# A change to a kernel

A Trainium2 kernel in raw Bass. Each change is traced through the code before it is run; then its result is given, and at the end why.

## The inputs

From the reference program:

~~~python
D_MODEL = 1024
BATCH = 1
SEQ = 512
DEPTH = 1
CHUNK = 64
N_META = 16
PAD = CHUNK - N_META
A_KDIM = 128
A_HEADS = D_MODEL // A_KDIM
A_FDIM = A_HEADS * A_KDIM
A_WIDTH = D_MODEL // 2
A_VDIM = A_WIDTH // A_HEADS
POOL_WINDOWS = (2, 4, 8, 16)
B_GROUPS = 4
B_WIDTH = D_MODEL // 2
B_GDIM = B_WIDTH // B_GROUPS
N_BRANCH = 2
SPLITS = (A_FDIM, 2 * A_FDIM, 2 * A_FDIM + A_WIDTH, 2 * A_FDIM + 2 * A_WIDTH,
          2 * A_FDIM + 2 * A_WIDTH + B_WIDTH, 2 * A_FDIM + 2 * A_WIDTH + B_WIDTH + D_MODEL)
IN_COLS = 2 * A_FDIM + 2 * A_WIDTH + B_WIDTH + N_BRANCH * D_MODEL
D_FF = ((8 * D_MODEL // 3 + 127) // 128) * 128
CONV_W = 3
EPS = 1e-6
DEPTH_2 = 2
HEAD_DIM = 64
N_Q_HEADS = 12
N_KV_HEADS_A = 4
N_MEM_HEADS = 4
N_MEM = 256
MIX_WIDTH = (N_Q_HEADS + N_MEM_HEADS) * HEAD_DIM
W_IN_A = (N_Q_HEADS + 2 * N_KV_HEADS_A + N_MEM_HEADS) * HEAD_DIM
W_IN_B = (3 * N_Q_HEADS + N_MEM_HEADS) * HEAD_DIM
WINDOW = 128
BLOCK = 128
GRID_W = 64
NA_ROWS_MAX = 8
NA_COLS = 16
def setup_inputs(seed=0):
    out = dict(first_inputs(seed))
    for name, value in second_inputs(seed + 1).items():
        if name != "x":
            out[name + "_2"] = value
    return out
def setup_inputs(seed=0):
    import zlib
    import numpy as np
    out = dict(_drawn_inputs(seed))
    spreads = {}
    factors = {'b_f': 8.0,
     'head_norm_g': 2.733,
     'conv_b': 8.0,
     'norm_mix_2': 6.479,
     'norm_ffn_2': 2.726,
     'norm_mem_2': 8.0,
     'norm_final_2': 2.875,
     'sink_a_2': 4.831}
    for name, (base, spread) in spreads.items():
        noise = np.random.default_rng([zlib.crc32(name.encode()), seed]).standard_normal(out[name].shape)
        drawn = base * np.exp(spread * noise) if base else spread * noise
        out[name] = __import__('jax').numpy.asarray(drawn.astype(out[name].dtype))
    for name, factor in factors.items():
        out[name] = (out[name] * factor).astype(out[name].dtype)
    return out
~~~

## The kernel

This version passes the check below. Parts that the changes do not touch are left out, as marked.

~~~python
from contextlib import ExitStack
import concourse.bass as bass
from concourse import mybir
from concourse.alu_op_type import AluOpType as ALU
ACT = mybir.ActivationFunctionType
AX = mybir.AxisListType
F32 = mybir.dt.float32
F32R = mybir.dt.float32r
U8 = mybir.dt.uint8
P = 128
D = 1024
KD = D // P
SEQ = 512
META = 16
T1 = META + SEQ
HALF = T1 // 2
EPS = 1e-6
HEADS = D // P
VD = 64
WIDTH = D // 2
LEVELS = 7
CHUNKS = SEQ // P
PADC = 16
# ... lines 24 to 27 left out
HD = 64
QH = 12
KVA = 4
MH = 4
AH = QH + MH
# ... lines 33 to 36 left out
SLOT = FH * P
UNIT = KD * P
def columns():
    at, n = {}, 0
    for name, width in (("lb0", 8), ("lb1", 8), ("norm1", 8), ("b_f", 8), ("head_g", 4), ("pool_scale", 4),
                        ("norm2", 8), ("conv_w", 3 * FT), ("conv_b", FT), ("final_g", 8), ("mix_g", 16),
                        ("ffn_g", 16), ("mem_g", 8), ("out_g", 8), ("sink", QH)):
        at[name] = n
# ... lines 45 to 48 left out
    at, n = {}, 0
    for name, width in (("ident", P), ("ones", P), ("pair_ones", P), ("restart", T1), ("first_counts", 64),
                        ("eps", 1), ("slopes", QH)):
        at[name] = n
# ... lines 53 to 55 left out
def build(nc, t):
    pc, cc = columns(), constant_columns()
    ctx = ExitStack()
    with ctx:
# ... lines 60 to 62 left out
        def sb(at, name, shape, dt=F32):
            size = 1 if dt == U8 else 4
            for n in shape[1:]:
                size *= n
            x = nc.alloc_sbuf_tensor_at(name, shape, dt, offset=at[0])
            at[0] += (size + 31) // 32 * 32
            return x
# ... lines 70 to 77 left out
        w_hi = [sb(fixed, f"w_hi{i}", [P, SLOT], F32R) for i in range(2)]
        w_lo = [sb(fixed, f"w_lo{i}", [P, SLOT], F32R) for i in range(2)]
        H = sb(fixed, "H", [P, KD, T1])
        z_hi = sb(fixed, "z_hi", [P, KD, T1], F32R)
        z_lo = sb(fixed, "z_lo", [P, KD, T1], F32R)
        region = fixed[0]
        at = [region]
        x_rows = sb(at, "x_rows", [P, CHUNKS, D])
        meta_rows = sb(at, "meta_rows", [META, D])
        at = [region]
        qf = sb(at, "qf", [P, 2 * HEADS, T1])
        gates = sb(at, "gates", [P, 2 * KD, T1])
        og = sb(at, "og", [P, 4, T1])
        pin = sb(at, "pin", [P, 4, PADC + T1])
        V = sb(at, "V", [P, CHUNKS, WIDTH])
        V0 = sb(at, "V0", [META, WIDTH])
        scratch = at[0]
        at = [scratch]
        sq = [sb(at, f"sq{i}", [P, T1]) for i in range(2)]
        acc = sb(at, "acc", [P, T1])
        rstd = sb(at, "rstd", [P, T1])
        sig = sb(at, "sig", [P, T1])
        z_now = [sq[0], sq[1], rstd, sig]
        row_scale = rstd
        mask_rows = nc.alloc_sbuf_tensor_at("mask_rows", [P, LEVELS * P], F32, offset=at[0])
        pool_a = sb(at, "pool_a", [P, PADC + T1])
        pool_b = sb(at, "pool_b", [P, PADC + T1])
        at = [scratch + 5 * 4 * T1]
# ... lines 106 to 112 stand in the diff
        g_hi = sb(at, "g_hi", [P, FH, T1], F32R)
        g_lo = sb(at, "g_lo", [P, FH, T1], F32R)
        ub = sb(at, "ub", [P, 4 + SEQ])
# ... lines 116 to 126 left out
        at = [scratch + 5 * 4 * T1]
# ... lines 128 to 136 left out
        at = [region]
# ... lines 138 to 141 left out
        at[0] = max(at[0], memory_end)
# ... lines 143 to 145 left out
        at = [fixed[0] - 2 * 4 * KD * T1]
        ls = [sb(at, f"ls{i}", [P, 4, 3 * P]) for i in range(3)]
        bias += [sb(at, f"bias{i}", [P, GRID_R * (48 + 32 + 32)]) for i in range(1, 3)]
        pts = [sb(at, f"pts{i}", [P, 3 * P]) for i in range(2)]
# ... lines 150 to 155 stand in the diff
        A = sb(at, "A", [P, T1])
        qe = sb(at, "qe", [P, SEQ])
# ... lines 158 to 163 stand in the diff
        dec = sb(at, "dec", [P, 4])
        vh = sb(at, "vh", [P, CHUNKS, VD])
        vh0 = sb(at, "vh0", [META, VD])
        spare = sb(at, "spare", [P, 1])
        pool_w = sb(at, "pool_w", [P, 4, P])
        ps = [ctx.enter_context(nc.psum_tensor(f"ps{i}", [P, 2, 512], F32)) for i in range(4)]
        def out528(i):
            return ps[i][:, :, 0:HALF]
        def two(x):
            return x.rearrange("p (b n) -> p b n", b=2)
# ... lines 174 to 180 left out
        def halves(x, l):
            h = 2 ** l
            lo = 0 if l <= 3 else META
            v = x[:, lo:T1].rearrange("p (n s h) -> p n s h", s=2, h=h)
            return v[:, :, 0, :], v[:, :, 1, :], v[:, :, 0, h - 1:h].to_broadcast([P, (T1 - lo) // (2 * h), h])
        def right_halves(x, l):
            return x.rearrange("p (n s h) -> p n s h", s=2, h=2 ** l)[:, :, 1, :]
        def chunked(x, n):
            return x.rearrange("p (c t) -> p c t", c=n)
        x_loaded, const_loaded, late_loaded = [sem("x_loaded0"), sem("x_loaded1")], sem("const_loaded"), sem("late")
        w_loaded = [sem("w_loaded0"), sem("w_loaded1")]
        hi_done = sem("hi_done")
        lo_done = sem("lo_done")
        used = sem("used")
        ps_free = [sem(f"ps_free{i}") for i in range(2)]
# ... lines 196 to 201 left out
        og_sig = sem("og_sig")
        vs = stage("v", "act", "dve")
        pools = stage("pool", "step", "ready", "sum", "free")
        mx = stage("mx", "ln", "scan", "sub", "exp", "mul_r", "mul_l", "k", "kd_sub", "kd_exp", "kd", "qe_exp",
                   "qe", "turn", "score_read", "kdt", "meta", "states", "vh", "o", "o_read")
        oas = stage("oa", "sq", "inv", "scaled", "z", "hi", "lo", "last_lo", "pin_lo", "sum")
# ... lines 208 to 237 left out
        mem_loaded, mem_step, mem_turned = sem("mem_loaded"), sem("mem_step"), sem("mem_turned")
# ... lines 239 to 252 left out
        for l in range(2):
            STREAM += [(f"qk{l}", (10, 14)[l], UNIT), (f"v{l}", (2, 8)[l], (UNIT, 2 * 384)[l]),
                       (f"out{l}", 8, UNIT)]
            for half in "ab":
                STREAM += [(f"up{l}_{half}", 2 * FH, UNIT), (f"down{l}_{half}", 8, SLOT)]
        UNITS, WIDTHS = {}, []
        for name, count, width in STREAM:
# ... lines 260 to 266 stand in the diff
                              [(f"qk{l}", (5, 7)[l], (5, 7)[l]), (f"out{l}", 4, 4)]
                              + [(f"{w}{l}_{h}", c, c) for h in "ab" for w, c in (("up", FH), ("down", 4))]]):
            FREED[name] = so_far
            so_far = (so_far[0] + a, so_far[1] + b)
        POOL_HEADS, NORM_HEADS = (0, 1, 2, 4), (3, 5, 7)
        def x_of(h, l):
            return X[(LEVELS * h + l) % 3]
# ... lines 274 to 324 left out
        def cols(w, c0, kt=KD, k0=0, width=P):
            return w[k0 * P:(k0 + kt) * P, bass.ds(c0, width)].rearrange("(k p) c -> p k c", p=P)
        def turn_of(level):
            return level + 1 if level <= 3 else level + 3
        @block.sync
        def _(sp):
            for c in range(CHUNKS):
# ... lines 332 to 335 left out
                sp.dma_start(x_rows[:, c, :], t["x"][0, c * P:(c + 1) * P, :]).then_inc(x_loaded[c // 2], 16)
            def load(n, s, src, kt=KD, width=P):
                sp.wait_ge(lo_done, n + 1)
# ... lines 339 to 345 left out
            sp.dma_start(mask_rows[:, :], t["level_masks"]).then_inc(late_loaded, 16)
            sp.dma_start(pool_w[:, :, :], t["w_pool"][0].rearrange("g c d -> c g d")).then_inc(late_loaded, 16)
# ... lines 348 to 359 left out
            for name, w in (("branch", w_branch), ("out", t["w_out"][0])):
                with sp.Fori(0, 4) as i:
                    n = UNITS[name] + 2 * i
                    load(n, 0, cols(w, i * (2 * P)))
# ... lines 364 to 370 stand in the diff
                    with sp.Fori(0, FH) as j:
                        n = UNITS[f"up{tag}_{half}"] + 2 * j
                        load(n, 0, cols(w_up, j * P + b * FH * P))
                        load(n + 1, 1, cols(w_up, j * P + (DFF + b * FH * P)))
                    with sp.Fori(0, 4) as i:
                        n = UNITS[f"down{tag}_{half}"] + 2 * i
# ... lines 377 to 386 left out
            def bias_load(h, r):
                sp.wait_ge(*atts[1].at("bias", h - 2))
# ... lines 389 to 393 left out
            for l in range(2):
# ... lines 395 to 406 left out
                n, kt, width = UNITS[f"v{l}"], (4, 2)[l], (KVA * HD, 384)[l]
# ... lines 408 to 425 left out
        def _(pool):
# ... lines 427 to 462 left out
            def head(h):
                pool.wait_ge(mx["k"], h + 1)
                for l in range(LEVELS):
                    left, _, _ = halves(x_of(h, l)[:, :], l)
                    kleft, _, _ = halves(kk[:, :], l)
# ... lines 468 to 532 left out
        def _(act):
            def split_hi(n, s, width=UNIT):
                act.wait_ge(w_loaded[s], (n - s) * 8 + 16)
                act.wait_ge(used, n + 1)
                act.activation(w_hi[s][:, 0:width], raw[s][:, 0:width], ACT.Copy).then_inc(hi_done, 1)
# ... lines 538 to 568 left out
            for k in range(KD):
                act.wait_ge(*n1.at("z", k + 1))
                act.activation(z_hi[:, k, :], z_now[k % 4][:, :], ACT.Copy).then_inc(n1["hi"], 1)
            n = UNITS["qf"]
            def qf_step(h):
                split_hi(n + 2 * h + 2, 0)
                act.wait_ge(used, n + 2 * h + 3)
                act.activation(two(sig[:, :]), out528(0), ACT.Sigmoid).then_inc(qs["sig"], 1)
                split_hi(n + 2 * h + 3, 1)
                act.wait_ge(used, n + 2 * h + 4)
                act.activation(two(qf[:, 2 * h + 1, :]), out528(1), ACT.Sigmoid, bias=vec("b_f", h))\
                   .then_inc(ps_free[1], 1)
            with act.Fori(0, HEADS) as h:
                qf_step(h)
            def logarithms(h):
                act.wait_ge(mx["scan"], h + 1)
                act.activation(lf[:, :], qf[:, 2 * h + 1, :], ACT.Ln, scale=lbc[:, 1, h:h + 1],
                               bias=lbc[:, 0, h:h + 1]).then_inc(mx["ln"], 1)
            n = UNITS["v"]
            split_hi(n + 2, 0)
            act.wait_ge(lb_step, 10)
            act.wait_ge(ps_free[1], FREED["v"][1] + 1)
            logarithms(0)
# ... lines 592 to 599 stand in the diff
                for s in range(2):
# ... lines 601 to 623 stand in the diff
                act.activation(qe[:, :], A[:, META:], ACT.Exp).then_inc(mx["qe_exp"], 1)
                act.activation(dec[:, 0:3], A[:, META + P - 1:META + 3 * P:P], ACT.Exp).then_inc(mx["qe_exp"], 1)
                if h and h % 2 == 0:
# ... lines 627 to 635 stand in the diff
                    act.activation(two(pin[:, g, PADC:]), out528(0), ACT.Identity, scale=vec("pool_scale", g))\
# ... lines 637 to 649 stand in the diff
                    split_hi(n + 2 * h + 3, 1)
            def taken(p):
                act.wait_ge(mx["o"], 2 * p + 3)
                act.activation(qf[:, 4 * p, META:], ps[3][:, 0, :], ACT.Copy).then_inc(mx["o_read"], 1)
                act.activation(qf[:, 4 * p, 0:META], ps[3][:, 1, 96:96 + META], ACT.Copy).then_inc(mx["o_read"], 1)
            def squared(p):
                act.wait_ge(mx["o_read"], 2 * p + 3)
                act.activation(qf[:, 4 * p + 1, :], qf[:, 4 * p, :], ACT.Square).then_inc(oas["sq"], 1)
            def inverse(p, i):
                act.wait_ge(oas["sum"], p + 1)
                act.activation(two(qf[:, 4 * p + 2, :]), out528(i), ACT.Ln, scale=1.0 / VD, bias=eps)\
                   .then_inc(pools["free"], 1)
                act.wait_ge(pools["free"], (4, 6, 7, 8)[p])
                act.activation(qf[:, 4 * p + 2, :], qf[:, 4 * p + 2, :], ACT.Exp, scale=-0.5).then_inc(oas["inv"], 1)
# ... lines 664 to 682 stand in the diff
                    act.activation(gates[:, HEADS + m, :], gates[:, HEADS + m, :], ACT.Sigmoid)\
                       .then_inc(brs["sig"], 1)
                    split_hi(n + m + 2, s)
                    act.wait_ge(brs["mixed"], m + 3)
                    act.activation(mix_hi[:, m, :], zt[s][:, :], ACT.Copy).then_inc(brs["hi"], 1)
            def residual_squares(name, tokens, sems, g=None, g2=None, order=None):
                n, freed = UNITS[name], FREED[name]
                def one(m, s, width):
                    if sems:
                        act.wait_ge(ps_free[s], freed[s] + 2 + m // 2)
                        hi, x, square = z_hi[:, m, 0:tokens], h_tile(tokens, m), sq[s][:, 0:tokens]
                        if order:
                            z, x, square = (ur, vr)[s][:, 0:tokens], natural(x), blocked(square)
                            if m >= 2:
                                act.wait_ge(*sems.at("z_lo", m - 1))
                            act.activation(blocked(z), x, ACT.Identity, scale=g(m)).then_inc(sems["z"], 1)
                            act.wait_ge(*sems.at("z", m + 1))
                            act.activation(hi, z, ACT.Copy).then_inc(sems["z_hi"], 1)
                        elif g:
                            act.activation(hi, x, ACT.Identity, scale=g(m)).then_inc(sems["z_hi"], 1)
# ... lines 703 to 791 left out
            def layer(l):
# ... lines 793 to 843 left out
                def copy(h, memory, b):
                    _, width = span(memory, b)
# ... lines 846 to 848 left out
                def step(h, r, n_, g):
                    mid, back = 1 <= n_ <= AH, 2 <= n_ < AH + 2
# ... lines 851 to 885 left out
        def _(dve):
            def split_lo(n, s, width=UNIT):
                dve.wait_ge(hi_done, n + 1)
                dve.tensor_tensor(w_lo[s][:, 0:width], raw[s][:, 0:width], w_hi[s][:, 0:width].bitcast(F32),
                                  ALU.subtract).then_inc(lo_done, 1)
# ... lines 891 to 960 left out
            for k in range(KD):
# ... lines 962 to 965 left out
                if k % 2:
                    dve.wait_ge(*n1.at("hi", k))
                    dve.tensor_tensor(z_lo[:, k - 1, :], z_now[(k - 1) % 4][:, :], z_hi[:, k - 1, :].bitcast(F32),
                                      ALU.subtract).then_inc(n1["even"], 1)
            n = UNITS["qf"]
            with dve.Fori(0, HEADS) as h:
                split_lo(n + 2 * h + 2, 0)
                dve.wait_ge(qs["sig"], h + 1)
                dve.tensor_tensor(two(qf[:, 2 * h, :]), out528(0), two(sig[:, :]), ALU.mult).then_inc(ps_free[0], 1)
                split_lo(n + 2 * h + 3, 1)
            def scan(h):
                dve.wait_ge(mx["ln"], h + 1)
                dve.tensor_tensor_scan(A[:, :], restart, lf[:, :], 0.0, ALU.mult, ALU.add).then_inc(mx["scan"], 1)
            def keys(h):
                if h:
                    dve.wait_ge(mx["mul_l"], LEVELS * h)
# ... lines 982 to 986 left out
            split_lo(n + 2, 0)
            split_lo(n + 3, 1)
            scan(0)
# ... lines 990 to 1023 stand in the diff
                    dve.wait_ge(mx["exp"], h * LEVELS + l + 1)
                    dve.tensor_tensor(right, right, qright, ALU.mult).then_inc(mx["mul_r"], 1)
                def take(h, l):
                    tt = turn_of(l)
                    dve.wait_ge(mx["turn"], 10 * h + tt + 2)
                    dve.wait_ge(mx["score_read"], 9 * h + (l + 3 if l <= 3 else l + 4))
# ... lines 1030 to 1032 left out
                    dve.copy_predicated(taken, mask.to_broadcast([P, 4, P // (2 * w), w]),
                                        ps[2][:, tt % 2, 0:SEQ // 2].rearrange("p (c n h) -> p c n h", c=4, h=w))\
                       .then_inc(mx["score_read"], 1)
                s0 = ps[3][0:META, 1, :]
                def take_meta(l):
# ... lines 1038 to 1055 stand in the diff
                    split_lo(n + 2 * h + 1, 1)
                dve.wait_ge(mx["qe_exp"], 2 * h + 1)
                dve.tensor_tensor(qe[:, :], qe[:, :], qf[:, 2 * h, META:], ALU.mult).then_inc(mx["qe"], 1)
                dve.wait_ge(mx["o"], h + 1)
                dve.wait_ge(mx["turn"], 10 * h + 2)
                dve.tensor_tensor(chunked(sc[:, :], 4), chunked(ps[2][:, 0, :], 4),
                                  ident.rearrange("p (c t) -> p c t", c=1).to_broadcast([P, 4, P]), ALU.mult)\
                   .then_inc(mx["score_read"], 1)
# ... lines 1064 to 1067 left out
                sub(h, 4)
                mul_right(3)
                split_lo(n + 2 * h + 2, 0)
                take(h, 2)
                sub(h, 5)
# ... lines 1073 to 1078 stand in the diff
                sub(h, 6)
                take_meta(1)
                mul_right(5)
                take_meta(2)
                dve.wait_ge(mx["turn"], 10 * h + 8)
# ... lines 1084 to 1086 left out
                for c in range(1, 4):
# ... lines 1088 to 1090 left out
                    x.then_inc(mx["states"] if c < 3 else mx["score_read"], 1)
                take(h, 4)
                mul_right(6)
                if h + 1 < HEADS:
                    dve.wait_ge(mx["sub"], (h + 1) * LEVELS)
                    scan(h + 1)
                    keys(h + 1)
                    dve.wait_ge(mx["scan"], h + 3)
# ... lines 1099 to 1104 left out
            def scaled_pair(p):
                tile = qf[:, 4 * p, :]
                dve.wait_ge(oas["inv"], p + 1)
                dve.scalar_tensor_tensor(tile, tile, vec("head_g", p), qf[:, 4 * p + 2, :],
                                         ALU.mult, ALU.mult).then_inc(oas["scaled"], 1)
                dve.wait_ge(oas["scaled"], p + 1)
# ... lines 1111 to 1120 stand in the diff
            dve.tensor_tensor(z_lo[:, 3, :], qf[:, 12, :], z_hi[:, 3, :].bitcast(F32), ALU.subtract)\
               .then_inc(oas["last_lo"], 1)
            n = UNITS["branch"]
            with dve.Fori(0, 4) as i:
                for s in range(2):
                    m = 2 * i + s
                    dve.wait_ge(used, n + m + 3)
                    dve.wait_ge(brs["sig"], 2 * m + 2)
# ... lines 1129 to 1136 left out
            def residual(name, tokens, sems, g=None, twice=False, order_in=None, order_out=None):
                n, freed = UNITS[name], FREED[name]
                if sems:
                    dve.memset(acc[:, 0:tokens], 0.0).then_inc(sems["acc"], 1)
                    if twice:
                        dve.memset(sig[:, 0:tokens], 0.0).then_inc(sems["acc"], 1)
                def add(m, s, i):
                    dve.wait_ge(used, n + m + 3)
# ... lines 1145 to 1155 left out
                if sems:
                    for m in range(8):
                        s = m % 2
                        add(m, s, m // 2)
                        if g:
                            lo, hi = z_lo[:, m, 0:tokens], z_hi[:, m, 0:tokens].bitcast(F32)
                            dve.wait_ge(ps_free[s], freed[s] + 2 + m // 2)
                            dve.wait_ge(*sems.at("z_hi", m + 1))
                            if order_out:
                                dve.tensor_tensor(lo, (ur, vr)[s][:, 0:tokens], hi, ALU.subtract)\
                                   .then_inc(sems["z_lo"], 1)
                            else:
                                dve.scalar_tensor_tensor(lo, h_tile(tokens, m), g(m), hi, ALU.mult, ALU.subtract)\
                                   .then_inc(sems["z_lo"], 1)
# ... lines 1170 to 1288 left out
            def layer(l):
# ... lines 1290 to 1352 left out
                def copy(h, memory, b):
                    _, width = span(memory, b)
# ... lines 1355 to 1412 left out
                for k in range(KD):
                    dve.wait_ge(*s.at("hi", k + 1))
                    dve.tensor_tensor(mix_lo[:, k, 0:SEQ], turn_bank(k), mix_hi[:, k, 0:SEQ].bitcast(F32),
                                      ALU.subtract).then_inc(s["lo"], 1)
# ... lines 1417 to 1425 left out
                dve.scalar_tensor_tensor(h_tile(SEQ, k), h_tile(SEQ, k), vec("out_g", k), psv(SEQ, 3),
                                         ALU.mult, ALU.mult).then_inc(norm_o["z"], 1)
        @block.tensor
# ... lines 1429 to 1439 stand in the diff
            def gemm(name, tokens, count, hi, lo, kt=KD, tile_ready=None, outs_of=None, after_unit=None, in_unit=None):
                n, freed = UNITS[name], FREED[name]
# ... lines 1442 to 1458 stand in the diff
                if tile_ready:
                    pair(0, tile_ready)
                    with pe.Fori(0, count - 1) as i:
                        pair(i + 1, None)
                else:
                    with pe.Fori(0, count) as i:
# ... lines 1465 to 1467 left out
            def late_tile(s):
                return lambda k: pe.wait_ge(*s.at("z_lo", k + 1))
# ... lines 1470 to 1498 left out
            pe.wait_ge(x_copied_odd, 4)
            norm_sum(n1, T1)
            norm_spread(n1, T1)
# ... lines 1502 to 1530 stand in the diff
                    if i == 0 and h:
                        pe.wait_ge(pools["free"], min(h, 6 if h < 8 else 7))
                    pe.wait_ge(lo_done, n + 2 * h + i + 3)
                for kq in (k, k + 1):
                    x = products(i, kq, 0, z_hi[:, kq, :], z_lo[:, kq, :], outs528(i), kq == 0, kq == KD - 1)
                if k + 2 == KD:
                    x.then_inc(used, 1)
            def scores(h, tt, x, l=None):
# ... lines 1539 to 1542 left out
                bank = ps[2][:, tt % 2, :]
# ... lines 1544 to 1546 left out
                for c in range(CHUNKS):
                    lo = META + c * P
                    if x is None:
                        out, queries = bank[:, c * P:(c + 1) * P], rhs[:, lo:lo + P]
                    else:
                        out = bank[:, c * P // 2:(c + 1) * P // 2].rearrange("p (n h) -> p n h", h=2 ** l)
                        queries = right_halves(rhs[:, lo:lo + P], l)
# ... lines 1554 to 1560 stand in the diff
            def decayed_keys(h):
                pe.wait_ge(mx["kd"], h + 1)
                pe.wait_ge(mx["score_read"], 9 * h + 6)
                pe.transpose(ps[2][0:META, 1, 0:P], kd[:, 0:META], ident)
                for c in range(1, 4):
                    x = pe.transpose(ps[2][:, 1, c * P:(c + 1) * P], kd[:, META + (c - 1) * P:META + c * P], ident)
                x.then_inc(mx["turn"], 1)
            def states(h):
                pe.wait_ge(mx["kdt"], 2 * h + 2)
                pe.wait_ge(mx["vh"], 2 * h + 2)
                pe.wait_ge(mx["score_read"], 9 * h + 7)
# ... lines 1572 to 1575 left out
                x.then_inc(mx["turn"], 1)
            def outputs(h):
                pe.wait_ge(mx["meta"], 5 * h + 5)
                pe.wait_ge(mx["score_read"], 9 * h + 11)
                pe.wait_ge(mx["qe"], h + 1)
                rows = slice(h % 2 * VD, (h % 2 + 1) * VD)
                pe.matmul(ps[3][rows, 1, 96:96 + META], vh0[:, :], sc0[:, :], start=True, stop=True)
                for c in range(CHUNKS):
                    cs = slice(c * P, (c + 1) * P)
                    pe.matmul(ps[3][rows, 0, cs], vh[:, c, :], sc[:, cs], start=True, stop=False)
                    x = pe.matmul(ps[3][rows, 0, cs], st[:, c, :], qe[:, cs], start=False, stop=True)
                x.then_inc(mx["o"], 1)
# ... lines 1588 to 1599 left out
            for h in range(HEADS):
# ... lines 1601 to 1608 left out
                pe.wait_ge(mx["score_read"], 9 * h + 1)
# ... lines 1610 to 1616 left out
                if h in POOL_HEADS + NORM_HEADS:
                    pe.wait_ge(ps_free[0], base[0] + 2 + h)
# ... lines 1619 to 1627 left out
                level(h, 4)
                gate(h, 1, 6)
                level(h, 5)
# ... lines 1631 to 1637 stand in the diff
                    pe.wait_ge(lo_done, n + m + 3)
                    pe.wait_ge(brs["mixed"], m + 1)
                    for k in (4, 5, 6, 7, 0, 1, 2, 3):
                        x = branch_tile(s, m, k)
                    x.then_inc(used, 1)
            def mixed_tile(k):
                pe.wait_ge(oas["lo"], k + 1)
# ... lines 1645 to 1655 stand in the diff
            pair_sum(3, 2)
            mixed_tile(1)
            mixed_tile(2)
            pe.wait_ge(lo_done, n + 4)
# ... lines 1660 to 1672 stand in the diff
            gemm("out", T1, 4, mix_hi, mix_lo, KD, lambda k: pe.wait_ge(brs["lo"], k + 3))
            def ffn(tag, tokens, s, norm, between=None):
                normed = SEQ if tag else T1
                for b, half in enumerate("ab"):
                    if b:
                        gemm(f"up{tag}_{half}", tokens, FH, z_hi, z_lo, KD, None, None if tag else conv_outs)
# ... lines 1679 to 1696 left out
            for l in range(2):
                for s in range(2):
                    pe.wait_ge(ps_free[s], freed[s] + 1 + (2 * l, l)[s])
# ... lines 1700 to 1726 left out
            def layer(l):
# ... lines 1728 to 1733 left out
                count, kt, width = ((2, 4, KVA * HD), (4, 2, 384))[l]
# ... lines 1735 to 1756 left out
                def scores(h, r, n_, b, kv):
                    memory = n_ >= QH
                    _, width = span(memory, b)
# ... lines 1760 to 1766 left out
                def turn(h, r, memory, b):
                    _, width = span(memory, b)
# ... lines 1769 to 1775 left out
                def values(h, r, memory, b, kv, n_):
                    _, width = span(memory, b)
# ... lines 1778 to 1912 left out
~~~

## The check

Each version is built for the chip and then run in the instruction-level simulator with its race detector on. The run must end, and the outputs must be finite and agree with the reference within bounds. A version can fail by a data race, a semaphore race, a deadlock, NaN or inf, wrong values, a read of memory that it has not written, or a refusal by the build. The simulator fills memory that was never written with NaN and refuses most reads of bytes that still belong to an earlier tile.

## Change 1, to the kernel above

~~~diff
--- before.py
+++ after.py
@@ -106,7 +106,7 @@
         zt = [sb(at, f"zt{i}", [P, T1]) for i in range(2)]
         ta = sb(at, "ta", [P, T1])
         tb = sb(at, "tb", [P, T1])
-        at = [region]
+        at = [region + 2 * HEADS * 4 * T1]
         mix_hi = sb(at, "mix_hi", [P, KD, T1], F32R)
         mix_lo = sb(at, "mix_lo", [P, KD, T1], F32R)
         at = [region]
@@ -150,6 +150,8 @@
         assert at[0] <= fixed[0]
         at = [region]
         out_rows = sb(at, "out_rows", [P, CHUNKS, D])
+        pin_hi, pin_lo = ([sb([region + slot * 4 * T1], f"pin_{kind}{g}", [P, T1], F32R) for g, slot in enumerate(slots)]
+                          for kind, slots in (("hi", (1, 3, 6, 11)), ("lo", (2, 5, 7, 15))))
         at = [scratch]
         lf = sb(at, "lf", [P, T1])
         kk = sb(at, "kk", [P, T1])
@@ -158,6 +160,7 @@
         kd = sb(at, "kd", [P, META + 3 * P])
         X = [sb(at, f"X{i}", [P, T1]) for i in range(3)]
         kdt = sb(at, "kdt", [P, 4, P])
+        og_sigma = [sb([at[0] - 4 * SEQ + i * 4 * T1], f"og_sigma{i}", [P, T1]) for i in range(2)]
         sc = sb(at, "sc", [P, SEQ])
         sc0 = sb(at, "sc0", [META, META])
         st = sb(at, "st", [P, 4, VD])
@@ -260,7 +263,7 @@
             UNITS[name] = len(WIDTHS)
             WIDTHS += [width] * count
         FREED, so_far = {}, (0, 0)
-        for name, a, b in ([("qf", 8, 8), ("v", 1, 0), ("pinog", 4, 4), ("gates", 8, 8),
+        for name, a, b in ([("qf", 8, 8), ("v", 0, 1), ("pinog", 4, 4), ("gates", 8, 8),
                             ("out", 4, 4)] + [(f"{w}_{h}", c, c) for h in "ab" for w, c in (("up", FH), ("down", 4))]
                            + [("mem", 4, 2)]
                            + [x for l in range(2) for x in
@@ -364,7 +367,8 @@
                     load(n + 1, 1, cols(w, i * (2 * P) + P))
             def ffn(tag, w_up, w_down):
                 for b, half in enumerate("ab"):
-                    if tag == "" and b == 0:
+                    if tag == "" and b == 1:
+                        sp.wait_ge(used, UNITS["up_a"] + 2)
                         sp.dma_start(mem_rows[:, :, :], t["mem_2"][0].rearrange("(c p) d -> p c d", p=P))\
                           .then_inc(mem_loaded, 16)
                         sp.dma_start(att_con[:, :], t["attention_constants"]).then_inc(att_loaded, 16)
@@ -592,8 +596,8 @@
             split_hi(n + 3, 1)
             split_hi(n + 4, 0)
             act.wait_ge(used, n + 6)
-            act.activation(V[:, 0:2, :], ps[0][:, :, :], ACT.Copy).then_inc(ps_free[0], 1)
-            act.activation(V0[:, :], ps[2][0:META, 0, :], ACT.Copy).then_inc(vs["act"], 1)
+            act.activation(V0[:, :], ps[1][0:META, 0, :], ACT.Copy).then_inc(ps_free[1], 1)
+            act.activation(V[:, 0:2, :], ps[2][:, :, :], ACT.Copy).then_inc(vs["act"], 1)
             split_hi(n + 5, 1)
             n = UNITS["pinog"]
             with act.Fori(0, 2) as i:
@@ -601,23 +605,32 @@
                     split_hi(n + 2 * i + s + 2, s)
                     act.wait_ge(used, n + 2 * i + s + 3)
                     act.activation(two(pin[:, 2 * i + s, PADC:]), out528(s), ACT.Copy).then_inc(ps_free[s], 1)
-            with act.Fori(0, 2) as i:
-                for s in range(2):
-                    split_hi(n + 2 * i + s + 6, s)
-                    act.wait_ge(used, n + 2 * i + s + 7)
-                    act.activation(two((sig, rstd)[s][:, :]), out528(s), ACT.Sigmoid).then_inc(og_sig, 1)
+            def expo(h, l):
+                lo = 0 if l <= 3 else META
+                x = x_of(h, l)
+                act.wait_ge(mx["sub"], h * LEVELS + l + 1)
+                act.activation(x[:, lo:], x[:, lo:], ACT.Exp).then_inc(mx["exp"], 1)
+            def first_decays(h):
+                expo(h, 0)
+                expo(h, 1)
+                act.wait_ge(mx["kd_sub"], 2 * h + 2)
+                act.activation(kd[:, :], kd[:, :], ACT.Exp).then_inc(mx["kd_exp"], 1)
+                expo(h, 2)
+            for j in range(4):
+                s = j % 2
+                if j == 2:
+                    first_decays(0)
+                    split_hi(n + j + 6, s)
+                act.wait_ge(used, n + j + 7)
+                if j >= 2:
+                    act.wait_ge(ps_free[s], FREED["pinog"][s] + 4)
+                act.activation(two(og_sigma[s][:, :]), out528(s), ACT.Sigmoid).then_inc(og_sig, 1)
+                if j != 2:
+                    split_hi(n + j + 6, s)
             n = UNITS["gates"]
             def head(h):
-                def expo(l):
-                    lo = 0 if l <= 3 else META
-                    x = x_of(h, l)
-                    act.wait_ge(mx["sub"], h * LEVELS + l + 1)
-                    act.activation(x[:, lo:], x[:, lo:], ACT.Exp).then_inc(mx["exp"], 1)
-                expo(0)
-                expo(1)
-                act.wait_ge(mx["kd_sub"], 2 * h + 2)
-                act.activation(kd[:, :], kd[:, :], ACT.Exp).then_inc(mx["kd_exp"], 1)
-                expo(2)
+                if h:
+                    first_decays(h)
                 act.wait_ge(mx["o"], h + 1)
                 if h and h % 2 == 0:
                     taken(h // 2 - 1)
@@ -627,9 +640,9 @@
                     squared(h // 2 - 1)
                 act.wait_ge(used, n + 2 * h + 3)
                 act.activation(two(gates[:, h, :]), out528(0), ACT.Copy).then_inc(ps_free[0], 1)
-                expo(3)
+                expo(h, 3)
                 split_hi(n + 2 * h + 2, 0)
-                expo(4)
+                expo(h, 4)
                 if h in POOL_HEADS:
                     g = POOL_HEADS.index(h)
                     act.wait_ge(pools["sum"], g + 1)
@@ -637,13 +650,16 @@
                        .then_inc(pools["free"], 1)
                 elif h in NORM_HEADS:
                     inverse(NORM_HEADS.index(h), 0)
-                expo(5)
+                expo(h, 5)
+                if h >= 6:
+                    for g in (2 * h - 12, 2 * h - 11):
+                        act.activation(pin_hi[g][:, :], pin[:, g, PADC:], ACT.Copy).then_inc(oas["hi"], 1)
                 if h + 1 < HEADS:
                     logarithms(h + 1)
                 act.wait_ge(mx["turn"], 10 * h + 7)
                 act.activation(kdt[0:META, 0, :], ps[2][0:META, 1, 0:P], ACT.Copy).then_inc(mx["kdt"], 1)
                 act.activation(kdt[:, 1:, :], chunked(ps[2][:, 1, P:], 3), ACT.Copy).then_inc(mx["kdt"], 1)
-                expo(6)
+                expo(h, 6)
                 act.wait_ge(used, n + 2 * h + 4)
                 act.activation(two(gates[:, HEADS + h, :]), out528(1), ACT.Copy).then_inc(ps_free[1], 1)
                 if h + 1 < HEADS:
@@ -664,19 +680,17 @@
             act.preload_act_table_set("natural_log_exp_and_others")
             for h in range(HEADS):
                 head(h)
-            for g in range(4):
-                act.activation(z_hi[:, 4 + g, :], pin[:, g, PADC:], ACT.Copy).then_inc(oas["hi"], 1)
+            for p in range(3):
+                act.wait_ge(oas["z"], p + 1)
+                act.activation(z_hi[:, p, :], qf[:, 4 * p, :], ACT.Copy).then_inc(oas["hi"], 1)
             split_hi(n + 17, 1)
             taken(3)
             squared(3)
-            for p in range(3):
-                act.wait_ge(oas["z"], p + 1)
-                act.activation(z_hi[:, p, :], qf[:, 4 * p, :], ACT.Copy).then_inc(oas["hi"], 1)
             inverse(3, 2)
             act.wait_ge(oas["z"], 4)
             act.activation(z_hi[:, 3, :], qf[:, 12, :], ACT.Copy).then_inc(oas["hi"], 1)
             n = UNITS["branch"]
-            with act.Fori(0, 4) as i:
+            for i in range(4):
                 for s in range(2):
                     m = 2 * i + s
                     act.activation(gates[:, m, :], gates[:, m, :], ACT.Sigmoid).then_inc(brs["sig"], 1)
@@ -990,34 +1004,52 @@
             keys(0)
             split_lo(n + 4, 0)
             dve.wait_ge(used, n + 6)
-            dve.tensor_copy(V[:, 2:4, :], ps[1][:, :, :]).then_inc(vs["dve"], 1)
+            dve.tensor_copy(V[:, 2:4, :], ps[3][:, :, :]).then_inc(vs["dve"], 1)
             split_lo(n + 5, 1)
             n = UNITS["pinog"]
             with dve.Fori(0, 2) as i:
                 split_lo(n + 2 * i + 2, 0)
                 split_lo(n + 2 * i + 3, 1)
-            with dve.Fori(0, 2) as i:
-                for s in range(2):
-                    split_lo(n + 2 * i + s + 6, s)
-                    dve.wait_ge(og_sig, 2 * i + s + 1)
-                    dve.tensor_tensor(two(og[:, 2 * i + s, :]), out528(s), two((sig, rstd)[s][:, :]), ALU.mult)\
-                       .then_inc(ps_free[s], 1)
+            def sub(h, l):
+                x = x_of(h, l)
+                left, right, _ = halves(x[:, :], l)
+                aleft, aright, ref = halves(A[:, :], l)
+                if l >= 3:
+                    dve.wait_ge(mx["turn"], 10 * h + turn_of(l - 3) + 2)
+                elif h:
+                    dve.wait_ge(mx["turn"], 10 * (h - 1) + turn_of(l + 4) + 2)
+                dve.tensor_tensor(right, aright, ref, ALU.subtract)
+                dve.tensor_tensor(left, ref, aleft, ALU.subtract).then_inc(mx["sub"], 1)
+            def key_decays():
+                dve.tensor_tensor(kd[:, 0:META], A[:, META - 1:META].to_broadcast([P, META]), A[:, 0:META],
+                                  ALU.subtract).then_inc(mx["kd_sub"], 1)
+                mid = chunked(A[:, META:META + 3 * P], 3)
+                dve.tensor_tensor(chunked(kd[:, META:], 3), mid[:, :, P - 1:P].to_broadcast([P, 3, P]), mid,
+                                  ALU.subtract).then_inc(mx["kd_sub"], 1)
+            def gated(j):
+                s = j % 2
+                dve.wait_ge(og_sig, j + 1)
+                dve.tensor_tensor(two(og[:, j, :]), out528(s), two(og_sigma[s][:, :]), ALU.mult)\
+                   .then_inc(ps_free[s], 1)
+            gated(0)
+            split_lo(n + 6, 0)
+            gated(1)
+            split_lo(n + 7, 1)
+            dve.wait_ge(pools["ready"], 4)
+            dve.wait_ge(mx["scan"], 2)
+            sub(0, 0)
+            sub(0, 1)
+            key_decays()
+            sub(0, 2)
+            split_lo(n + 8, 0)
+            gated(2)
+            gated(3)
+            split_lo(n + 9, 1)
             n = UNITS["gates"]
             dve.wait_ge(masks_ready, 1)
-            dve.wait_ge(pools["ready"], 4)
             dve.wait_ge(ps_free[0], FREED["gates"][0] + 1)
             dve.wait_ge(ps_free[1], FREED["gates"][1] + 1)
             def head(h):
-                def sub(h, l):
-                    x = x_of(h, l)
-                    left, right, _ = halves(x[:, :], l)
-                    aleft, aright, ref = halves(A[:, :], l)
-                    if l >= 3:
-                        dve.wait_ge(mx["turn"], 10 * h + turn_of(l - 3) + 2)
-                    elif h:
-                        dve.wait_ge(mx["turn"], 10 * (h - 1) + turn_of(l + 4) + 2)
-                    dve.tensor_tensor(right, aright, ref, ALU.subtract)
-                    dve.tensor_tensor(left, ref, aleft, ALU.subtract).then_inc(mx["sub"], 1)
                 def mul_right(l):
                     _, right, _ = halves(x_of(h, l)[:, :], l)
                     _, qright, _ = halves(qf[:, 2 * h, :], l)
@@ -1038,18 +1070,10 @@
                     dve.wait_ge(mx["meta"], 5 * h + l + 1)
                     dve.copy_predicated(sc0[:, :], masks[0:META, l, 0:META],
                                         s0[:, (l + 1) * META:(l + 2) * META]).then_inc(mx["meta"], 1)
-                if h == 0:
-                    dve.wait_ge(mx["scan"], 2)
-                    sub(0, 0)
-                    sub(0, 1)
-                dve.tensor_tensor(kd[:, 0:META], A[:, META - 1:META].to_broadcast([P, META]), A[:, 0:META],
-                                  ALU.subtract).then_inc(mx["kd_sub"], 1)
-                mid = chunked(A[:, META:META + 3 * P], 3)
-                dve.tensor_tensor(chunked(kd[:, META:], 3), mid[:, :, P - 1:P].to_broadcast([P, 3, P]), mid,
-                                  ALU.subtract).then_inc(mx["kd_sub"], 1)
                 if h:
+                    key_decays()
                     take(h - 1, 6)
-                sub(h, 2)
+                    sub(h, 2)
                 mul_right(0)
                 mul_right(1)
                 if h:
@@ -1073,6 +1097,11 @@
                 mul_right(4)
                 if h in NORM_HEADS:
                     scaled_pair(NORM_HEADS.index(h))
+                if h >= 6:
+                    for g in (2 * h - 12, 2 * h - 11):
+                        dve.wait_ge(oas["hi"], g + 1)
+                        dve.tensor_tensor(pin_lo[g][:, :], pin[:, g, PADC:], pin_hi[g][:, :].bitcast(F32),
+                                          ALU.subtract).then_inc(oas["pin_lo"], 1)
                 take(h, 3)
                 dve.tensor_tensor(sc0[:, :], s0[:, 0:META], ident[0:META, 0:META], ALU.mult).then_inc(mx["meta"], 1)
                 take_meta(0)
@@ -1111,10 +1140,6 @@
                 dve.tensor_tensor(tile, tile, og[:, p, :], ALU.mult).then_inc(oas["z"], 1)
             for h in range(HEADS):
                 head(h)
-            for g in range(4):
-                dve.wait_ge(oas["hi"], g + 1)
-                dve.tensor_tensor(z_lo[:, 4 + g, :], pin[:, g, PADC:], z_hi[:, 4 + g, :].bitcast(F32), ALU.subtract)\
-                   .then_inc(oas["pin_lo"], 1)
             split_lo(n + 17, 1)
             scaled_pair(3)
             dve.wait_ge(oas["hi"], 8)
@@ -1429,11 +1454,17 @@
         def _(pe):
             uses = [0, 0]
             def products(s, k, w0, rhs_hi, rhs_lo, outs, first, last):
-                for w, rhs, a, b in ((w_hi, rhs_hi, first, False), (w_hi, rhs_lo, False, False),
-                                     (w_lo, rhs_hi, False, last)):
+                rounded(s, k, w0, rhs_hi, rhs_lo, outs, first)
+                return rest(s, k, w0, rhs_hi, outs, last)
+            def rounded(s, k, w0, rhs_hi, rhs_lo, outs, first):
+                for rhs, a in ((rhs_hi, first), (rhs_lo, False)):
                     for out, lo, width in outs:
-                        x = pe.matmul(out, w[s][:, w0 + k * P:w0 + (k + 1) * P], rhs[:, lo:lo + width],
-                                      start=a, stop=b)
+                        pe.matmul(out, w_hi[s][:, w0 + k * P:w0 + (k + 1) * P], rhs[:, lo:lo + width],
+                                  start=a, stop=False)
+            def rest(s, k, w0, rhs_hi, outs, last):
+                for out, lo, width in outs:
+                    x = pe.matmul(out, w_lo[s][:, w0 + k * P:w0 + (k + 1) * P], rhs_hi[:, lo:lo + width],
+                                  start=False, stop=last)
                 return x
             def outs528(i):
                 return [(ps[i][:, b, 0:HALF], b * HALF, HALF) for b in range(2)]
@@ -1442,17 +1473,25 @@
                 def pair(i, tile_ready):
                     for s in range(2):
                         pe.wait_ge(ps_free[s], freed[s] + 1 + i)
-                        pe.wait_ge(lo_done, n + 2 * i + s + 3)
                         if outs_of:
                             outs = outs_of(s)
                         else:
                             outs = outs528(s) if tokens == T1 else [(ps[s][:, 0, 0:tokens], 0, tokens)]
-                        for k in range(kt):
-                            if tile_ready and s == 0:
-                                tile_ready(k)
-                            x = products(s, k, 0, hi[:, k, :], lo[:, k, :], outs, k == 0, k == kt - 1)
-                            if in_unit and tile_ready and s == 1 and k == 3:
-                                in_unit()
+                        if tile_ready:
+                            pe.wait_ge(lo_done, n + 2 * i + s + 3)
+                            for k in range(kt):
+                                if s == 0:
+                                    tile_ready(k)
+                                x = products(s, k, 0, hi[:, k, :], lo[:, k, :], outs, k == 0, k == kt - 1)
+                                if in_unit and s == 1 and k == 3:
+                                    in_unit()
+                        else:
+                            pe.wait_ge(hi_done, n + 2 * i + s + 1)
+                            for k in range(kt):
+                                rounded(s, k, 0, hi[:, k, :], lo[:, k, :], outs, k == 0)
+                            pe.wait_ge(lo_done, n + 2 * i + s + 3)
+                            for k in range(kt):
+                                x = rest(s, k, 0, hi[:, k, :], outs, k == kt - 1)
                         x.then_inc(used, 1)
                         if after_unit and tile_ready and s == 0:
                             after_unit()
@@ -1502,29 +1541,31 @@
             gemm("qf", T1, HEADS, z_hi, z_lo, KD, z_tile(n1))
             uses = [HEADS, HEADS]
             n = UNITS["v"]
-            pe.wait_ge(ps_free[0], uses[0] + 1)
-            pe.wait_ge(ps_free[1], uses[1] + 1)
-            into = [(ps[0], 0, META), (ps[0], 1, META + P), (ps[1], 0, META + 2 * P), (ps[1], 1, META + 3 * P),
-                    (ps[2], 0, 0)]
+            into = [(ps[2], 0, META), (ps[2], 1, META + P), (ps[3], 0, META + 2 * P), (ps[3], 1, META + 3 * P)]
             for i in range(4):
                 pe.wait_ge(lo_done, n + i + 3)
                 s = i % 2
-                for kk_ in range(2):
-                    k = 2 * i + kk_
-                    for zz, ww, a, b in ((z_hi, w_hi, k == 0, False), (z_lo, w_hi, False, False),
-                                         (z_hi, w_lo, False, k == KD - 1)):
-                        for buf, bank, lo in into:
-                            x = pe.matmul(buf[:, bank, :], zz[:, k, lo:lo + P], ww[s][:, kk_ * 512:(kk_ + 1) * 512],
-                                          start=a, stop=b)
-                x.then_inc(used, 1)
-            uses = [uses[0] + 1, uses[1]]
-            pe.wait_ge(vs["dve"], 1)
+                def value_products(into):
+                    for kk_ in range(2):
+                        k = 2 * i + kk_
+                        for zz, ww, a, b in ((z_hi, w_hi, k == 0, False), (z_lo, w_hi, False, False),
+                                             (z_hi, w_lo, False, k == KD - 1)):
+                            for buf, bank, lo in into:
+                                x = pe.matmul(buf[:, bank, :], zz[:, k, lo:lo + P],
+                                              ww[s][:, kk_ * 512:(kk_ + 1) * 512], start=a, stop=b)
+                    return x
+                value_products(into)
+                if i == 0:
+                    pe.wait_ge(ps_free[1], uses[1] + 1)
+                value_products([(ps[1], 0, 0)]).then_inc(used, 1)
+            uses = [uses[0], uses[1] + 1]
             gemm("pinog", T1, 4, z_hi, z_lo)
             uses = [uses[0] + 4, uses[1] + 4]
             n = UNITS["gates"]
             base = list(uses)
             pe.wait_ge(late_loaded, 32)
             pe.wait_ge(vs["act"], 1)
+            pe.wait_ge(vs["dve"], 1)
             def gate(h, i, k):
                 if k == 0:
                     pe.wait_ge(ps_free[i], base[i] + 1 + h)
@@ -1554,7 +1595,7 @@
                     x_ = pe.matmul(out, lhs[:, lo:lo + P], queries, start=True, stop=True)
                 x_.then_inc(mx["turn"], 1)
             def level(h, l):
-                pe.wait_ge(mx["score_read"], 9 * h + (2, 3, 4, 5, 8, 8, 9)[l])
+                pe.wait_ge(mx["score_read"], 9 * h + (2, 3, 4, 5, 6, 8, 9)[l])
                 pe.wait_ge(mx["mul_r"], h * LEVELS + l + 1)
                 pe.wait_ge(mx["mul_l"], h * LEVELS + l + 1)
                 scores(h, turn_of(l), x_of(h, l), l)
@@ -1631,7 +1672,8 @@
             level(HEADS - 1, 6)
             n = UNITS["branch"]
             def branch_tile(s, m, k):
-                return products(s, k, 0, z_hi[:, k, :], z_lo[:, k, :], outs528(2 * s + k // 4), k % 4 == 0, k % 4 == 3)
+                hi, lo = (z_hi[:, k, :], z_lo[:, k, :]) if k < 4 else (pin_hi[k - 4][:, :], pin_lo[k - 4][:, :])
+                return products(s, k, 0, hi, lo, outs528(2 * s + k // 4), k % 4 == 0, k % 4 == 3)
             def branch_pair(i):
                 for s in range(2):
                     m = 2 * i + s
@@ -1645,11 +1687,12 @@
                 return branch_tile(0, 0, k)
             pe.wait_ge(lo_done, n + 3)
             pe.wait_ge(ps_free[1], FREED["out"][1] + 1)
-            for k in range(4, 8):
-                pe.wait_ge(oas["pin_lo"], k - 3)
-                branch_tile(0, 0, k)
-                if k == 4:
-                    outputs(HEADS - 1)
+            pe.wait_ge(oas["pin_lo"], 4)
+            branch_tile(0, 0, 4)
+            branch_tile(0, 0, 5)
+            outputs(HEADS - 1)
+            branch_tile(0, 0, 6)
+            branch_tile(0, 0, 7)
             pe.wait_ge(ps_free[0], FREED["out"][0] + 1)
             pe.wait_ge(pools["free"], 7)
             mixed_tile(0)
@@ -1660,13 +1703,12 @@
             pe.wait_ge(mx["o_read"], 9)
             for k in (4, 5, 6, 7):
                 branch_tile(1, 1, k)
-            pe.wait_ge(pools["free"], 8)
-            branch_tile(1, 1, 0)
-            branch_tile(1, 1, 1)
             pe.wait_ge(oas["last_lo"], 1)
             branch_tile(0, 0, 3).then_inc(used, 1)
-            branch_tile(1, 1, 2)
-            branch_tile(1, 1, 3).then_inc(used, 1)
+            pe.wait_ge(pools["free"], 8)
+            for k in range(4):
+                x = branch_tile(1, 1, k)
+            x.then_inc(used, 1)
             with pe.Fori(0, 3) as i:
                 branch_pair(i + 1)
             pe.wait_ge(brs["mixed"], 9)
~~~

### Trace

1. The diff, in order:
- `mix_hi`/`mix_lo` move from `region` to `region + 2*HEADS*4*T1`.
- New `pin_hi`/`pin_lo` sit in qf slots 1,3,6,11 and 2,5,7,15. New `og_sigma` pair overlays `kdt` onward.
- `FREED["v"]` becomes (0,1).
- `mem_rows` and `att_con` loads move to the second ffn half, with a `used` wait.
- V goes to ps[2] and ps[3], V0 to ps[1].
- ACT and DVE: og sigmoids unrolled, head 0's first decays hoisted, pin splits at h>=6, z_hi copies earlier, branch loop unrolled.
- PE: `products` split in two, `gemm` waits on `hi_done` first, `vs["dve"]` wait moved, level 4's constant 8→6, branch order changed.

2. mix overlay. A slot is 4*528 = 2112 bytes, a multiple of 32; qf takes 16 slots, so `mix_hi[m]` is exactly gates slot m and `mix_lo[m]` is gates slot 8+m. Can mix_hi[m] overwrite an unread gate? ACT waits `brs["mixed"], m + 3`. PE's `brs["mixed"], m + 1`, with two PSUM sets, shows a bump of 2, so m+3 means mix m is finished. Sigmoid m+1 touches slots m+1 and 9+m only. Closed. mix_lo's writing line is left out; it follows `brs["hi"]` by name.

3. Pin slots against qf tenants. `squared(p)` uses 4p+1, `inverse(p)` 4p+2, `taken(p)` 4p.
- h=6 writes hi into 1,3 and lo into 2,5. Slots 1 and 2 belonged to p=0 (ended by `scaled_pair(0)` at h=3); slot 5 was p=1's square, and DVE waited `oas["inv"], 2`, behind ACT's `oas["sum"], 2`. Slot 3 was read by `logarithms(1)` and `keys(1)`, both in head 0.
- h=7 writes hi into 6,11 and lo into 7,15. Slot 6 was last read by `scaled_pair(1)` at h=5 on DVE; ACT reaches its write after `mx["sub"]` waits of head 7. Slot 15 is f of head 7, read by `logarithms(7)` in ACT's head 6; DVE's scan(7) waited `mx["ln"], 8`.
- The last pair uses 12,13,14. No pin slot is hit afterwards in the branch.

4. Is `pin` complete when h=6 reads it? Pool writes by ACT occur at h=0,1,2,4, and ACT itself waits `pools["free"]` 6 in `inverse(1)` at h=5: the count is 1,2,3, then 4 from the norm at h=3, 5 at h=4, 6. Closed. `oas["hi"]` still counts pins 1–4, z 5–7, last 8, so DVE's `g + 1` and `oas["hi"], 8` hold.

5. Deadlock around the pins: ACT does expo 5, then pins. Expo 5 needs `sub(h,5)`, which DVE issues before `mul_right(4)` and the pin wait. At h=7 `scaled_pair(2)` needs `inverse(2)`, earlier on ACT. No cycle.

6. og_sigma bytes from scratch: lf 0, kk 2112, A 4224, qe 6336, kd 8384, X 9984–16320, kdt 16320, sc 18368, sc0 20416, st 20480. og_sigma0 is 16320–18432, og_sigma1 18432–20544. They cover kdt, sc, sc0 and 64 bytes of st. sc and sc0 are first written by DVE in head 0, after gated(3); kdt by ACT after turn 7, which needs PE work behind DVE's takes. st's write lines (around 1084–1090) are partly left out, within DVE's head.
Rewrite for j=2: ACT waits `ps_free[0], 8+4`. Values: 9 after qf, 10 and 11 from pin, 12 from gated(0). For j=3: 9+4 = 13; 10 after V0, 11, 12, then gated(1) gives 13. Both close.

7. Hoisted decays. X[0] at 9984 and X[1] overlap `mask_rows` (10560–14144) and pool_a/pool_b (10560–14912). `masks_ready` is now waited after the subs: can sub(0,0) destroy masks unread? DVE waits `pools["ready"], 4` first. The pooling buffers lie on the same mask bytes (pool_a starts at 10560), so the masks must be consumed before pooling runs, and ready 4 follows both. The converting lines are left out; the overlay supports the order. kd lies on the old sig and rstd, whose qf use ended earlier.

8. Weight splits in the hoist. ACT order: hi n+6, n+7, decays, n+8, n+9; DVE order: lo n+6, n+7, subs, n+8, n+9. Could they block? ACT's decays need sub 3 and kd_sub 2, all issued by DVE before its `split_lo(n+8)`. `split_hi(n+8)` needs used n+9, i.e. og unit 2, whose weights are already split. Pooling needs only the pin units. No cycle is found.

9. V banks. PE waits `ps_free[1], 9`, the end of qf, before ps[1]; ps[2] and ps[3] were last used by the norm, finished before V through the z readiness waits in qf's first unit. V0's ACT copy gives ps_free[1] = 10, matching `freed` (8,9)+1. The last `value_products` increments `used`, after all reads of that weight. vs["act"] now follows V0 and V; ScalarE is strict FIFO per the Trainium skill's TensorE page, so V0 is older. Scores reuse ps[2]/ps[3] only after both vs waits. Gates base is (12,13); gated(2) and gated(3) bring 13 and 14, as `base+1` asks.

10. gemm. `lo_done` after unit u is u+3 (bump 2), while `hi_done` is u+1 by DVE's `hi_done, n + 1`. The new wait `n + 2*i + s + 1` is exactly that unit. `split_hi(u+2)` waits used u+3, so w_hi stays stable. Does reordering break PSUM bits? All starts still come first at k=0, in the same order over outs; later matmuls have start False. By the PSUM page only the first clears bits. Activation tiles were awaited in pair 0, or belong to an earlier product such as qf.

11. Level 4's constant. score_read starts at 2: the ident read brings 9h+3, take(l) 9h+4..7, states 9h+8. Level 4 is tt 7, bank 1; that bank's previous contents are the decayed keys (tt 5), read by ACT. PE waited `mx["kdt"], 2h+2` in `states(h)`, and the turn numbering (6 before 7) places states earlier. States wait 9h+7, the read of tt 4 in bank 0, so their output is in bank 0 by that wait, away from level 4. Level 5 (bank 0) still waits 8. The old 8 was slack.

12. Branch order. pin_lo 4 is reached in DVE's head 7. Tiles 4–7 of unit 0 go to ps[1], outputs(7) to ps[3]; tile 3 into ps[0] waits last_lo; unit 1's tiles 4–7 go to ps[3] after o_read 9, and 0–3 to ps[2] after pools free 8. `used` rises for unit 0, then 1. last_lo needs only inverse(3), whose pair_sum is earlier on PE. z_hi[0..2] overwrites follow ACT's wait for the last gates unit.

13. mem_rows: `used >= UNITS["up_a"] + 2` means every unit before up_a is done, so mix is dead. SP reaches it after down_a's loads. A consumer in the first half would hang; those lines are left out, but FREED puts `mem` after down_b. g_hi (slots 0–10) and g_lo (11–21) are written after the out product. Any early write of `ub`, which would meet mix_lo, is not printed.

14. Forecast: no fault survives in the printed lines. The riskiest new access is sub(0,0) over mask_rows before `masks_ready`, closed by `dve.wait_ge(pools["ready"], 4)`. Residual doubt rests on unprinted users of mem_rows and ub. The version is expected to pass.

Verdict before the run: it passes the check (chance of passing: 80 in 100).

### Result

The version passed the check. It also gave the right result on a Trainium2 chip.

## Why change 1 passed

A near version failed with a data race:

~~~text
RaceCondition: Single-core race (core 0)
WRITE(mem_rows_95) without proper synchronization with prior op READ(mix_lo_86) which is PE instruction #3132, but this WRITE is only synchronized with PE instructions through #3116. The current op is SDMA packets on HWDGE queue of SP (qSPDynamicHW) engines 0,1,2,3,4,5,6,7,8,9,10,11,12,13,14,15 (#69 on engine 0).
Prior Instruction I-9212 :  PE Matmult out=[dt.float32@ps0_set+512:[[1024, 128], [1, 264]]] in=[dt.float32r@mix_lo_86_set+1848:[[4224, 128], [1, 264]], dt.float32r@w_hi0_58_set+384:[[1408, 128], [1, 128]]] start_tensor_calc=False stop_tensor_calc=False tile_size=(128, 128) tile_position=(0, 0) 
[cut]
~~~

From that version to this one:

~~~diff
--- before.py
+++ after.py
@@ -368,5 +368,6 @@
             def ffn(tag, w_up, w_down):
                 for b, half in enumerate("ab"):
-                    if tag == "" and b == 0:
+                    if tag == "" and b == 1:
+                        sp.wait_ge(used, UNITS["up_a"] + 2)
                         sp.dma_start(mem_rows[:, :, :], t["mem_2"][0].rearrange("(c p) d -> p c d", p=P))\
                           .then_inc(mem_loaded, 16)
@@ -690,6 +691,5 @@
             act.activation(z_hi[:, 3, :], qf[:, 12, :], ACT.Copy).then_inc(oas["hi"], 1)
             n = UNITS["branch"]
-            act.preload_act_table_set("sigmoid_and_others")
-            with act.Fori(0, 4) as i:
+            for i in range(4):
                 for s in range(2):
                     m = 2 * i + s
~~~

The riskiest place is the bytes shared by `mix_lo` and `mem_rows`. The change moves `mix_lo` to `region + 2 * HEADS * 4 * T1` plus the eight `mix_hi` tiles. PE reads it through the whole `out` product, while SP, running ahead, loads `mem_rows` by DMA.

The near version issued that DMA at `b == 0`, straight after the `out` loads. The last such load, for unit `UNITS["up_a"] - 1`, waits for `lo_done` at `UNITS["up_a"]`. Through `split_hi`'s `used` wait this proves only unit `UNITS["up_a"] - 5` finished. The message agrees: the write is ordered through PE instruction #3116, but #3132 still reads `mix_lo`.

The passing version puts the load at `b == 1`, after `sp.wait_ge(used, UNITS["up_a"] + 2)`. `used` reaches u + 3 after unit u, so this count covers every unit before `up_a`, all of `out` included. That wait at `b == 0` would also cover `out`; not run. The near version's activation-table preload and `Fori` loop do not touch this pair.

The rule, from the message and code: with no barrier between, a DMA write over bytes that another engine's instructions read needs a semaphore proving the older tile's last reader done. The kernel before the change loaded at `b == 0` and passed, likely because `mix_lo` lay in slots 8 to 15 of `region`; `mem_rows`' offset is not printed.

The trace in hindsight. Step 13 decided it: `used >= UNITS["up_a"] + 2` covers all of `out`.

Step 13 is false on "`ub`, which would meet mix_lo". With `FH` 11 (half of `D_FF` 2816 over 128), `g_hi` and `g_lo` fill slots 0 to 21 and `ub` takes 2064 bytes in slot 22. `mix_hi` holds 16 to 23, so `ub` meets `mix_hi[6]`.

Step 14 ranked `mask_rows` riskiest; the near run shows that `mem_rows` was the place that broke. Steps 2, 7, 9 and 13 rested partly on left-out lines: the `mix_lo` write, the mask conversion, the norm's banks, and the users of `mem_rows` and `ub`. The pass settles the `mem_rows` and `ub` doubts for the simulator's race detector, and the chip gave the right result.

To carry over. When a change moves a buffer onto bytes that a later DMA fills, work out which last reader the issuing queue's waits prove finished at that DMA, and compare it with the moved buffer's last read.
